# A change to a kernel

A Trainium2 kernel in raw Bass. Each change is traced through the code before it is run; then its result is given, and at the end why.

## The inputs

From the reference program:

~~~python
D_MODEL = 1024
BATCH = 1
SEQ = 512
DEPTH = 2
CTX_LEN = 256
GRID_W = 64
N_MIXERS = 2
N_CONV_LAYERS = (DEPTH + 1) // 2
N_RET_LAYERS = DEPTH // 2
CONV_WIDTH = 31
RET_HEADS = 4
RET_DK = D_MODEL // RET_HEADS
RET_DV = D_MODEL // RET_HEADS
RET_QK = RET_HEADS * RET_DK
RET_V = RET_HEADS * RET_DV
RET_IN = 2 * RET_QK + 3 * RET_V
RET_CHUNK = 128
FFN_DIM = ((8 * D_MODEL // 3 + 127) // 128) * 128
FFN_CONV_WIDTH = 3
ROPE_BASE = 10000.0
NORM_EPS = 1e-6
GN_EPS = 1e-5
kernel_name = "hybrid_conformer_retention_dit"
_drawn_inputs = setup_inputs
def setup_inputs(seed: int = 0) -> dict:
    key = jax.random.key(seed)
    ks = jax.random.split(key, 32)
    f32 = jnp.float32
    d, f = D_MODEL, FFN_DIM
    na, nb = N_CONV_LAYERS, N_RET_LAYERS
    def nrm(k, shape, scale):
        return jax.random.normal(k, shape, f32) * scale
    base_decay = jnp.asarray(np.log(-np.log(1.0 - 2.0 ** (-5.0 - np.arange(RET_HEADS)))), dtype=f32)
    return {
        "x": nrm(ks[0], (BATCH, SEQ, d), 1.0),
        "c": nrm(ks[1], (BATCH, d), 1.0),
        "ctx": nrm(ks[2], (BATCH, CTX_LEN, d), 1.0),
        "c_ctx": nrm(ks[3], (d,), 1.0),
        "ada_w": nrm(ks[4], (DEPTH, d, 6 * d), 0.5 * d ** -0.5),
        "ada_b": nrm(ks[5], (DEPTH, 6 * d), 0.01),
        "norm1_g": 1.0 + nrm(ks[6], (DEPTH, d), 0.02),
        "norm2_g": 1.0 + nrm(ks[7], (DEPTH, d), 0.02),
        "conv_pw1_w": nrm(ks[8], (na, d, 2 * d), d ** -0.5),
        "conv_pw1_b": nrm(ks[9], (na, 2 * d), 0.01),
        "conv_dw_w": nrm(ks[10], (na, CONV_WIDTH, d), CONV_WIDTH ** -0.5),
        "conv_dw_b": nrm(ks[11], (na, d), 0.01),
        "conv_ln_g": 1.0 + nrm(ks[12], (na, d), 0.02),
        "conv_ln_b": nrm(ks[13], (na, d), 0.01),
        "conv_pw2_w": nrm(ks[14], (na, d, d), d ** -0.5),
        "conv_pw2_b": nrm(ks[15], (na, d), 0.01),
        "ret_w_in": nrm(ks[16], (nb, d, RET_IN), d ** -0.5),
        "ret_w_out": nrm(ks[17], (nb, RET_V, d), RET_V ** -0.5),
        "ret_decay_f": base_decay[None, :] + nrm(ks[18], (nb, RET_HEADS), 0.01),
        "ret_decay_b": base_decay[None, :] + nrm(ks[19], (nb, RET_HEADS), 0.01),
        "ret_gn_f": 1.0 + nrm(ks[20], (nb, RET_V), 0.02),
        "ret_gn_b": 1.0 + nrm(ks[21], (nb, RET_V), 0.02),
        "ffn_w_in": nrm(ks[22], (DEPTH, d, 2 * f), d ** -0.5),
        "ffn_dw_w": nrm(ks[23], (DEPTH, FFN_CONV_WIDTH, f), FFN_CONV_WIDTH ** -0.5),
        "ffn_dw_b": nrm(ks[24], (DEPTH, f), 0.01),
        "ffn_w_out": nrm(ks[25], (DEPTH, f, d), f ** -0.5),
        "final_g": 1.0 + nrm(ks[26], (d,), 0.02),
    }
def setup_inputs(seed=0):
    import zlib
    import numpy as np
    out = dict(_drawn_inputs(seed))
    spreads = {}
    factors = {'ada_b': 2.978,
     'norm1_g': 5.068,
     'norm2_g': 6.264,
     'conv_pw1_b': 8.0,
     'conv_dw_b': 8.0,
     'conv_ln_g': 8.0,
     'conv_ln_b': 8.0,
     'conv_pw2_b': 8.0,
     'ret_gn_f': 8.0,
     'ret_gn_b': 8.0,
     'ffn_dw_b': 8.0,
     'final_g': 2.792}
    for name, (base, spread) in spreads.items():
        noise = np.random.default_rng([zlib.crc32(name.encode()), seed]).standard_normal(out[name].shape)
        drawn = base * np.exp(spread * noise) if base else spread * noise
        out[name] = __import__('jax').numpy.asarray(drawn.astype(out[name].dtype))
    for name, factor in factors.items():
        out[name] = (out[name] * factor).astype(out[name].dtype)
    return out
~~~

## The kernel

This version passes the check below. Parts that the changes do not touch are left out, as marked.

~~~python
from contextlib import ExitStack
import concourse.bass as bass
from concourse import mybir
F32 = mybir.dt.float32
F32R = mybir.dt.float32r
ALU = mybir.AluOpType
ACT = mybir.ActivationFunctionType
ds = bass.ds
P = 128
D = 1024
KT = D // P
LAT, CTX = 512, 256
TOK = LAT + CTX
LT, CT = LAT // P, CTX // P
PART = CTX
DEPTH = 2
# ... lines 17 to 32 left out
RING = 4
# ... lines 34 to 47 left out
S_XT = 0
S_PW1 = S_XT + 12
# ... lines 50 to 79 left out
DW_W = 256
FFN_DW_W = 512
GROUP = 4
FIRST_GROUPS = [0, 2, 1, 3]
# ... lines 84 to 91 left out
def backbone(nc, x, c, ctx_tok, c_ctx, ada_w, ada_b, norm1_g, norm2_g, pw1_w, pw1_b, dw_w, dw_b, ln_g, ln_b,
             pw2_w, pw2_b, ret_w_in, ret_w_out, decay_f, decay_b, gn_f, gn_b, ffn_w_in, ffn_dw_w, ffn_dw_b,
             ffn_w_out, final_g, eye, ages, tri_low, tri_up, rope_row, rope_col, token_cols, out):
    with ExitStack() as stack:
        def sb(name, shape, dt=F32, where=stack):
            return where.enter_context(nc.sbuf_tensor(name, shape, dt))
        def sem(name):
            return stack.enter_context(nc.semaphore(name))
        X = sb("X", [P, KT, TOK])
        H_hi = sb("H_hi", [P, KT, TOK], F32R)
        H_lo = sb("H_lo", [P, KT, TOK], F32R)
        w_raw = sb("w_raw", [P, RING, KT * P])
        w_hi = sb("w_hi", [P, RING, KT * P], F32R)
        w_lo = sb("w_lo", [P, RING, KT * P], F32R)
        rstd = sb("rstd", [P, TOK])
        sq = sb("sq", [P, 2, TOK])
        tmp = sb("tmp", [P, 2, TOK])
        par = sb("par", [P, 768])
        ident = sb("ident", [P, P])
        mean_of = sb("mean_of", [P, P])
        eps = sb("eps", [P, 2])
        silu_c = sb("silu_c", [P, KT, 32])
        mod = sb("mod", [P, DEPTH, 48, 2])
        gain = sb("gain", [P, DEPTH, 2, KT, 2])
# ... lines 116 to 141 left out
        with ExitStack() as ph:
            mid_hi = sb("mid_hi", [P, 8, TOK], F32R, ph)
            mid_lo = sb("mid_lo", [P, 8, TOK], F32R, ph)
            m32 = sb("m32", [P, 2, TOK], F32, ph)
# ... lines 146 to 160 left out
        flat_tmp, flat_sq = (a[:].rearrange("p a b -> p (a b)") for a in (tmp, sq))
        upad = [flat_tmp[:, 0:PADW], flat_sq[:, 0:PADW]]
# ... lines 163 to 170 left out
        def ada_row(m):
# ... lines 172 to 174 left out
            return flat_tmp[:, 2 * TOK - GROUP * P:] if beside else ada_row0[:]
        ada_tail = w_raw[:, 2:4, :].rearrange("p s n -> p (s n)").rearrange("p (k n) -> p k n", n=GROUP * P)
# ... lines 177 to 185 left out
        kctx = q_dec.rearrange("p a b -> p (a b)").rearrange("p (d t v) -> p d t v", d=2, t=CT)
        vctx = rot.rearrange("p (t v) -> p t v", t=CT)
        xin = conv[:, :, :].rearrange("p a b -> p (a b)")[:, 0:6 * D].rearrange("p (t d) -> p t d", t=6)
        prow = tmp[:, :, :].rearrange("p a b -> p (a b)")[:, 0:768].rearrange("p (a b) -> p a b", b=P)
        otok = w_raw[:]
# ... lines 191 to 199 stand in the diff
        slot_read = [sem("slot_read0"), sem("slot_read1")]
        par_rows = sem("par_rows")
        tap_rows = sem("tap_rows")
        consts_in = sem("consts_in")
        eye_in = sem("eye_in")
        ages_in = sem("ages_in")
        tokens_in = [sem("tokens_in0"), sem("tokens_in1"), sem("tokens_in2")]
        ada_first_in = [sem(f"ada_first_in{g}") for g in range(4)]
# ... lines 208 to 210 left out
        filled = sem("filled")
        par_T = sem("par_T")
        par_ready = sem("par_ready")
# ... lines 214 to 225 left out
        diag_ready = sem("diag_ready")
        rows_ready = sem("rows_ready")
        xn_ready = sem("xn_ready")
# ... lines 229 to 290 left out
        LATS, CTXS = slice(0, LAT), slice(LAT, TOK)
        FIRST_CTX = [ps[:, 2, 0:CTX], ps[:, 6, 0:CTX]]
        def part(t):
            return slice(t * PART, (t + 1) * PART)
        def groups(both):
            return [(0, LATS), (1, CTXS)] if both else [(0, LATS)]
# ... lines 297 to 311 left out
        def xg(t, j):
            if t:
                return X[:, j, CTXS]
            return m32[:, j // 3, (j % 3) * PART:(j % 3 + 1) * PART] if j < 6 else sq[:, j - 6, CTXS]
# ... lines 316 to 320 left out
            return (PRODS - 2) * b + n - (1 if n < ACT_EVEN else 2)
        def xn(j, cols=slice(0, TOK)):
            return conv[:, j, cols]
        block = stack.enter_context(nc.Block())
        def load_first(eng, m, half):
            rows = slice(half * D // 2, (half + 1) * D // 2)
# ... lines 327 to 332 stand in the diff
                    (C_COL, 8, c.rearrange("b (t p) -> (b t) p", p=P)),
                    (C_COL + 8, 8, c_ctx.rearrange("(t p) -> t p", p=P)),
                    (0, 96, ada_b.rearrange("l (t p) -> (l t) p", p=P)),
                    (NORM1, 16, norm1_g.rearrange("l (t p) -> (l t) p", p=P)),
                    (NORM2, 16, norm2_g.rearrange("l (t p) -> (l t) p", p=P)),
                    (PW1_B, 16, pw1_b.rearrange("l (t p) -> (l t) p", p=P)),
# ... lines 339 to 346 left out
                    (FFN_DW_W, 66, ffn_dw_w[0].rearrange("k (t p) -> (k t) p", p=P)),
                    (FFN_DW_W + 128, 66, ffn_dw_w[1].rearrange("k (t p) -> (k t) p", p=P))]):
                r0 = lo % P
                sp.dma_start(prow[r0:r0 + rows, lo // P, :], src).then_inc(par_rows if lo < DW_W else tap_rows, 16)
                if n == 0:
                    sp.dma_start(ident[:], eye).then_inc(eye_in, 16)
            for dst, src in ((rrow[:], rope_row), (rcol[:], rope_col), (tcol[:], token_cols),
                             (decay_log[:, 0:HEADS], decay_f.to_broadcast([P, HEADS])),
                             (decay_log[:, HEADS:], decay_b.to_broadcast([P, HEADS]))):
                sp.dma_start(dst, src).then_inc(consts_in, 16)
            def load(unit, r, src):
                if not (isinstance(unit, int) and unit < RING):
                    sp.wait_ge(lo_ready, unit - (RING - 1))
                k = src.shape[0] // P
                sp.dma_start(w_raw[:, r, 0:k * P].rearrange("p (k n) -> p k n", n=P),
                             src.rearrange("(k p) n -> p k n", p=P)).then_inc(raw_ready[r], 16)
            def load_pairs(first, w, half, n):
# ... lines 364 to 368 left out
                with sp.Fori(0, n // 2) as i:
                    body(i)
            def load_cols(first, w, n):
                with sp.Fori(0, n // 2) as i:
# ... lines 373 to 382 left out
            def load_conv(unit):
                if unit < 2 * KT:
                    col = unit // 2 * P + (1 - unit % 2) * D
                    load(unit, unit % RING, pw1_w[0][:, col:col + P])
                else:
                    col = (unit - 2 * KT) * P
                    load(unit, unit % RING, pw2_w[0][:, col:col + P])
            def load_group(m):
                layer, g = (m % 2, m // 2 - 2 + (4 if m % 2 == 0 else 0)) if m < 20 else (1, m - 12)
                for half in range(2):
                    sp.wait_ge(ada_done, 2 * m - 1 + half)
# ... lines 394 to 402 stand in the diff
            load_group(4)
            for b in range(KT + 2):
                load_conv(2 * b + 4)
                load_conv(2 * b + 5)
                for m in (2 * b + 5, 2 * b + 6):
                    if m < 24:
                        load_group(m)
            load_ffn(FFN0, 0)
            for h in range(HEADS):
                for part in range(5):
                    for u in range(2):
                        unit = 2 * (RET + 5 * h + part) + u
                        load(unit, unit % RING, ret_w_in[0][:, part * D + h * DH + u * P:part * D + h * DH + (u + 1) * P])
            load_cols(RET_OUT, ret_w_out[0], KT // 2)
            load_ffn(FFN1, 1)
            def store(t, c, half):
                tok = (2 * t + c) * P
                sp.dma_start(out[0][tok:tok + P, out_cols(half)], otok[:, 2 * t + c, out_cols(half)]).then_inc(stored, 16)
            for n in range(4):
                sp.wait_ge(out_by_act, n + 1)
                store(0, n % 2, n // 2)
            for half in range(2):
                sp.wait_ge(out_by_act, 4 + half + 1)
                store(1, 0, half)
                sp.wait_ge(out_by_dve, half + 1)
                store(1, 1, half)
            sp.wait_ge(stored, 16 * KT)
        @block.gpsimd
        def _(pool):
            nc.gpsimd.memset(mean_of[:], 1.0 / D).then_inc(filled, 1)
            nc.gpsimd.memset(eps[:, 0:1], NORM_EPS).then_inc(filled, 1)
# ... lines 434 to 444 stand in the diff
            def add_products(b, ns):
                p = b % 2
                for n in ns:
                    at = add_at(b, n)
                    pool.wait_ge(prod_ready, PRODS * b + n + 1)
                    if at:
# ... lines 451 to 455 left out
            def finish_rows(b):
# ... lines 457 to 465 left out
                pool.wait_ge(slot_read[1], S_PW1 // 2 + b + 1)
# ... lines 467 to 478 left out
            for j in range(KT):
                if j < KT - 1:
                    pool.wait_ge(centered, KT + j + 1)
                else:
                    pool.wait_ge(slot_read[0], S_LN // 2 + 1)
                square_centered(1, j)
            pool.wait_ge(slot_read[1], S_LN // 2 + 1)
# ... lines 486 to 502 left out
        def _(pe):
            def mm(o, a, b, first, last):
                return nc.tensor.matmul(o, a, b, start=first, stop=last, skip_group_check=True)
            def slot_free(s, half):
# ... lines 507 to 509 left out
                if not (isinstance(half, int) and half < 1):
                    pe.wait_ge(slot_read[p], half)
            def unit_product(unit, r, kt, src, streams, ready=None, done=unit_done, k0=0, k1=None, first_done=None):
                s_hi, s_lo = src
                pe.wait_ge(lo_ready, unit + 1)
                for n, (o, toks) in enumerate(streams):
                    for k in range(k0, kt if k1 is None else k1):
# ... lines 517 to 519 left out
                        for a, b in ((a_hi, s_hi), (a_hi, s_lo), (a_lo, s_hi)):
                            m = mm(o, a, b[:, k, toks], k == 0 and a is a_hi and b is s_hi, k == kt - 1 and a is a_lo)
# ... lines 522 to 528 left out
            def pair_block(blk, q, s, half, src, both, ready):
                slot_free(s, half)
                for h in range(2):
                    streams = [(slot(s % 2, h), LATS)]
                    if both:
                        streams.append((slot(s % 2, 2)[:, h * CTX:(h + 1) * CTX], CTXS))
                    unit_product(2 * blk + h, 2 * q + h, KT, src, streams, ready)
            def sum_squares(norm, t):
# ... lines 537 to 539 left out
                mm(stat_bank(norm, t), mean_of[:], rstd[:, part(t)], True, True).then_inc(sq_summed, 1)
            def sum_tiles(norm, t, squared, n_at, steps, src):
                for n in range(steps):
                    pe.wait_ge(squared, n_at + n + 1)
                    tiles = src(n)
                    for a, tile in enumerate(tiles):
                        last = n == steps - 1 and a == len(tiles) - 1
                        m = mm(stat_bank(norm, t), mean_of[:], tile, n == 0 and a == 0, last)
                    m.then_inc(sq_summed if n == steps - 1 else stat_used, 1)
            def first_two(blk, s, kt, src, both, ready):
                streams = [[(ps[:, u, :], LATS)] + ([(FIRST_CTX[u], CTXS)] if both else []) for u in range(2)]
# ... lines 551 to 565 left out
            def part_slot_free(s, n):
                if n < 2:
                    slot_free(s + n, None)
                elif n >= 6:
                    pe.wait_ge(slot_read[(s + n) % 2], (s + n) // 2 - 2)
# ... lines 571 to 581 left out
            def retention_out(blk, s, norm):
                src, early = (y_hi, y_lo), KT - 2
                streams = [[(ps[:, OUT_BANK[u], :], LATS)] for u in range(FULL)]
# ... lines 585 to 596 left out
            def out_phase_norm(blk, s, kt, src, both, ready, norm):
                first_two(blk, s, kt, src, both, ready)
                for u in range(2, FULL):
                    slot_free(s + u, None)
                    streams = [(slot((s + u) % 2, 0), LATS)] + \
                        ([(slot((s + u) % 2, 2)[:, 0:CTX], CTXS)] if both else [])
# ... lines 603 to 611 left out
            def token_sums(t, tiles):
                bank = 6 + (PARTS_BEFORE[5] + t) % 2
                for c in range(2):
                    for n, tile in enumerate(tiles):
                        m = mm(ps[:, bank, c:c + 1], tile[:, t * PART + c * P:t * PART + (c + 1) * P], mean_of[:, 0:1],
                               n == 0, n == len(tiles) - 1)
                m.then_inc(sq_summed, 1)
            def last_out_phase(blk, s, kt, src, ready):
                first_two(blk, s, kt, src, False, ready)
                for u in range(2, FULL):
                    slot_free(s + u, None)
                    unit_product(2 * blk + u, u, kt, src, [(slot((s + u) % 2, 0), LATS)], ready)
                unit, s = 2 * blk + FULL, s + FULL
                for t in range(2):
                    for i in range(4):
# ... lines 627 to 629 left out
                        elif n >= 6:
                            pe.wait_ge(slot_read[(s + n) % 2], (s + n) // 2)
                        unit_product(unit + i, i, kt, src, [(last_slot(s, n), part(t))], None, unit_done if t else part_done)
                        if n == 4:
# ... lines 634 to 636 left out
                            for k in (2, 3):
                                pe.wait_ge(slot_read[(s + k) % 2], (s + k) // 2 + 1)
# ... lines 639 to 652 left out
            def ada_products(m):
# ... lines 654 to 656 left out
                for half in range(2):
                    if first:
                        pe.wait_ge(ada_first_in[m], 32)
# ... lines 660 to 662 left out
                    for k in range(KT // 2):
                        o = mm(ps[32 * k:32 * k + 32, 6, :], silu_c[:, half * (KT // 2) + k, :], w[:, k, :],
# ... lines 665 to 685 left out
            token_transposes(1)
            def par_transposes(blocks, bank):
                for n, (j, rows) in enumerate(blocks):
                    m = nc.tensor.transpose(ps[:, bank, n * P:n * P + rows], prow[0:rows, j, :], ident[0:rows, 0:rows])
                m.then_inc(par_T, 1)
# ... lines 691 to 706 stand in the diff
                streams = [(slot(0, 1 - h), LATS), (ps[:, 2 if h else 5, 0:CTX], CTXS)]
                unit_product(h, h, KT, (H_hi, H_lo), streams, (h0_lo_ready, 0), unit_done if k1 == KT else None, k0, k1,
                             value_lat_done if h and k1 == KT else None)
            for p in range(2):
                pe.wait_ge(slot_read[p], S_PW1 // 2)
# ... lines 712 to 715 left out
            pe.wait_ge(par_ready, 2)
# ... lines 717 to 726 left out
            def pw1_body(i):
                for q in range(2):
# ... lines 729 to 731 left out
                    for h in range(2):
                        if h == 0:
                            pe.wait_ge(sig_ready, b)
                        else:
                            pe.wait_ge(slot_read[0], b + S_PW1 // 2)
                        unit_product(4 * i + (2 * q + h), 2 * q + h, KT, (H_hi, H_lo),
                                     [(slot(0, 1 - h), LATS), (ps[:, 2 if h else 5, 0:CTX], CTXS)],
# ... lines 739 to 749 left out
            for j in range(KT):
# ... lines 751 to 756 left out
                mm(slot(0, 0), mean_of[:], conv[:, j, 0:LAT], j == 0, j == KT - 1)
                m = mm(slot(0, 2)[:, 0:CTX], mean_of[:], conv[:, j, CTX_OUT:OUTW], j == 0, j == KT - 1)
# ... lines 759 to 765 left out
            for t in range(3):
                for i in range(4):
# ... lines 768 to 771 left out
                    if n == 1:
                        pe.wait_ge(slot_read[1], S_LN // 2 + 1)
# ... lines 774 to 779 left out
            def ffn(blk, s, layer, both):
# ... lines 781 to 784 left out
                for q, t in order:
                    if t == 0:
                        slot_free(s + q, None)
                    for h in range(2):
                        o = slot(q, 2)[:, h * CTX:(h + 1) * CTX] if t == 2 else slot(q, h)[:, part(t)]
# ... lines 790 to 795 left out
                for c_no, n in enumerate(CHUNKS):
# ... lines 797 to 802 left out
                    elif layer == DEPTH - 1:
# ... lines 804 to 810 left out
            def token_major(blk, streams):
                u0 = 2 * blk % RING
                pe.wait_ge(lo_ready, 2 * blk + 2)
                for o, t0 in streams:
                    for k in range(KT):
                        b_hi, b_lo = (w[:, u0:u0 + 2, k * P:(k + 1) * P] for w in (w_hi, w_lo))
                        a_hi, a_lo = (a[:, k, t0:t0 + P] for a in H2)
                        mm(o, a_hi, b_hi, k == 0, False)
                        mm(o, a_hi, b_lo, False, False)
                        m = mm(o, a_lo, b_hi, False, k == KT - 1)
# ... lines 821 to 831 left out
            def context_state(h, s):
                slot_free(s + 3, None)
                pe.wait_ge(slot_read[0], (s + 2) // 2 + 1)
                for d in range(2):
                    for f in range(2):
                        for t in range(CT):
                            m = mm(ps[:, 3 + d, f * DH:(f + 1) * DH], kctx[:, d, t, f * P:(f + 1) * P], vctx[:, t, :],
# ... lines 839 to 841 left out
            for h in range(HEADS):
                blk, s = RET + 5 * h, S_RET + HEAD_USES * h
                slot_free(s, None)
                for t in range(1 if h else 2):
                    for u in range(2):
                        toks = LATS if h else part(t)
# ... lines 848 to 858 left out
                for u in range(2):
                    unit_product(2 * blk + u, (2 * blk + u) % RING, KT, H2, [(slot(1, u), LATS)], None,
# ... lines 861 to 868 left out
                for j in range(LT):
# ... lines 870 to 874 left out
                    for f in range(2):
                        m = mm(ps[:, 6 + j % 2, :], kT[:, f, j * P:(j + 1) * P], qT[:, f, :], f == 0, f == 1)
# ... lines 877 to 879 left out
                for d in range(2):
# ... lines 881 to 886 left out
                    for i in range(LT):
                        o = ps[:, 3 + i // 2, (i % 2) * DH:(i % 2 + 1) * DH]
                        js = range(0, i + 1) if d == 0 else range(i, LT)
                        for n, j in enumerate(js):
                            at = sum((LT - a) if d == 0 else (a + 1) for a in range(j)) + (i - j if d == 0 else i)
                            mm(o, scores[:, d, at * P:(at + 1) * P], V[:, j, :], n == 0, False)
                        for f in range(2):
                            m = mm(o, (q_dec if d == 0 else kT)[:, f, i * P:(i + 1) * P], state[:, d, f, :], False, f == 1)
                    m.then_inc(score_done, 1)
            retention_out(RET_OUT, S_RET_OUT, 4)
            ffn(FFN1, S_FFN1, 1, False)
        @block.scalar
        def _(act):
            A = nc.scalar.activation
            def split_hi(unit, r):
# ... lines 902 to 908 stand in the diff
            def split_hi_at(base, i, off):
# ... lines 910 to 916 stand in the diff
                return ps[:, 3 * p + b, :]
            def square(norm, u, w, t=None):
                cols = slice(0, w) if t is None else part(t)
                n = sq_count(norm, u, t)
                if u >= FULL and t is not None and u - 2 < FULL and norm != 2:
                    act.wait_ge(ssq_ready, add_count(norm, u - 2))
                elif u >= 3:
                    act.wait_ge(ssq_ready, add_count(norm, u - 2, t))
                A((rstd if u == 0 else sq[:, u % 2])[:, cols], X[:, u, cols], ACT.Square).then_inc(sq_ready, 1)
# ... lines 926 to 928 left out
            def norm_hi(norm, t, tiles):
# ... lines 930 to 937 left out
                for n, j in enumerate(tiles):
# ... lines 939 to 943 left out
                    A(b, b, ACT.Silu, scale=par[:, LN_G + j:LN_G + j + 1], bias=par[:, LN_B + j:LN_B + j + 1]) \
# ... lines 945 to 958 left out
            act.wait_ge(filled, 4)
            for s in range(S_PW1):
                t, jj = s // 4, s % 4
                if s == 8:
                    act.wait_ge(par_ready, 1)
                    for v in range(2):
                        A(silu_c[:, :, v], par[:, C_COL + 8 * v:C_COL + 8 * v + 8], ACT.Silu).then_inc(silu_c_ready, 1)
                act.wait_ge(xT_done, s + 1)
                A(X[:, 2 * jj:2 * jj + 2, part(t)], bank(s % 2, 0).rearrange("p (a n) -> p a n", a=2), ACT.Copy) \
                    .then_inc(slot_read[s % 2], 1)
# ... lines 969 to 973 left out
            def first_hi(j):
                act.wait_ge(mod_ready, 2 if j < KT // 2 else 4)
                act.wait_ge(xn_ready, j + 1)
                for m, toks in groups(True):
                    a = A(H_hi[:, j, toks], xn(j, toks), ACT.Identity, scale=gain[:, 0, 0, j, m:m + 1],
# ... lines 979 to 989 left out
            def products(b, ns):
                for n in ns:
                    odd = n >= ACT_EVEN
                    j = n - ACT_EVEN if odd else DVE_EVEN + n
                    col = DW_W + KT * (2 * j + (1 if odd else 0)) + b
                    w = par[:, col:col + 1]
# ... lines 996 to 1003 left out
                    if n == ACT_EVEN:
                        a = A(dst, frm, ACT.Identity, scale=w, bias=par[:, DW_B + b:DW_B + b + 1])
# ... lines 1006 to 1008 left out
            def gates(b):
                act.wait_ge(unit_done, 2 * b + 1)
                if b:
                    act.wait_ge(slot_read[0], S_PW1 // 2 + b)
                bias = par[:, PW1_B + KT + b:PW1_B + KT + b + 1]
                A(rstd[:, LATS], bank(0, 1), ACT.Sigmoid, bias=bias)
                A(rstd[:, CTXS], ps[:, 5, 0:CTX], ACT.Sigmoid, bias=bias).then_inc(sig_ready, 1)
# ... lines 1016 to 1018 left out
            for b in range(KT):
                act.wait_ge(slot_read[0], S_PW1 // 2 + b + 1)
# ... lines 1021 to 1043 left out
            A(rstd[:, part(2)], bank(0, 2)[:, 0:PART], ACT.Copy).then_inc(slot_read[1], 1)
# ... lines 1045 to 1049 left out
            def gated(p, both, gates, bias=None, lat=None, ctx=None):
# ... lines 1051 to 1057 left out
                a.then_inc(slot_read[p], 1)
            def gated_part(p, b, t, gates, bias=None):
                A(tmp[:, p, part(t)], bank(p, b)[:, 0:PART], ACT.Identity, scale=gates[t // 2],
                  bias=0.0 if bias is None else bias[t // 2]).then_inc(slot_read[p], 1)
# ... lines 1062 to 1130 left out
            def last_out_phase(blk, s, x_at):
# ... lines 1132 to 1142 left out
                for t in range(2):
                    for i in range(4):
                        u, e = FULL + i, FULL + 4 * t + i
                        last = t == 1 and i == 3
                        if not last:
# ... lines 1148 to 1153 left out
                            A(tmp[:, p, part(t)], last_slot(s + FULL, 4 * t + i), ACT.Identity, scale=gate[u], bias=0.0) \
                                .then_inc(slot_read[p], 1)
# ... lines 1156 to 1174 left out
            def ffn(blk, s, layer, both, x_at):
                f = 0
                for c_no, n in enumerate(CHUNKS):
                    act.wait_ge(x_updated, x_at)
                    def pairs(i):
                        for q in range(2):
# ... lines 1181 to 1194 left out
                            act.wait_ge(slot_read[q], i + (s // 2 + 1))
# ... lines 1196 to 1221 left out
            for h in range(HEADS):
# ... lines 1223 to 1242 left out
                A(vctx.rearrange("p a b -> p (a b)"), ps[:, 2, :], ACT.Copy).then_inc(slot_read[0], 1)
# ... lines 1244 to 1246 left out
                A(state[:].rearrange("p d f v -> p (d f v)"), ps[:, 3:5, :].rearrange("p a b -> p (a b)"),
                  ACT.Copy).then_inc(slot_read[1], 1)
# ... lines 1249 to 1251 left out
                for d in range(2):
# ... lines 1253 to 1255 left out
                    A(gate.rearrange("p a b -> p (a b)"), ps[:, 0:2, :].rearrange("p a b -> p (a b)"), ACT.Silu) \
                        .then_inc(slot_read[0], 1)
# ... lines 1258 to 1269 left out
        def _(dve):
# ... lines 1271 to 1291 left out
            def norm_scale(norm, t, tiles):
                for j in tiles:
# ... lines 1294 to 1298 left out
                    else:
                        layer, half, m = modulation_of(norm, t)
                        o = v.scalar_tensor_tensor(b, X[:, j, part(t)], gain[:, layer, half, j, m:m + 1], rstd[:, part(t)],
# ... lines 1302 to 1320 left out
            def ada_sum(m, layer, g):
                dve.wait_ge(ada_T, m + 1)
                v.tensor_reduce(mod[:, layer, GROUP * g:GROUP * (g + 1), :],
                                ps[:, 7, :].rearrange("p (t j c) -> p t c j", j=4, c=32)[:, :, 0:2, :],
                                mybir.AxisListType.X, ALU.add).then_inc(mod_sum, 1)
            def modulation(m, layer, t0, t1, at):
                dve.wait_ge(mod_sum, m + 1)
                v.tensor_tensor(mod[:, layer, t0:t1, :], mod[:, layer, t0:t1, :],
                                two(par[:, ADA_B + 48 * layer + t0:ADA_B + 48 * layer + t1]), ALU.add) \
# ... lines 1330 to 1332 left out
                for sub, (col, g) in enumerate(((8, NORM1), (32, NORM2))):
                    if t0 <= col < t1:
                        v.scalar_tensor_tensor(gain[:, layer, sub], mod[:, layer, col:col + KT, :], 1.0,
                                               two(par[:, g + KT * layer:g + KT * (layer + 1)]), ALU.add, ALU.mult) \
                            .then_inc(mod_ready, 1)
            def first_modulation(m, half):
                dve.wait_ge(mod_sum, m)
                js = slice(half * GROUP, (half + 1) * GROUP)
                rows = par[:, ADA_B:ADA_B + 2 * KT].rearrange("p (a j) -> p a j", a=2)[:, :, js]
                cols = mod[:, 0, 0:2 * KT, :].rearrange("p (a j) c -> p a j c", a=2)[:, :, js, :]
                v.tensor_tensor(cols, cols, rows.unsqueeze(3).to_broadcast([P, 2, GROUP, 2]), ALU.add).then_inc(mod_ready, 1)
                dve.wait_ge(mod_ready, 2 * half + 1)
                v.scalar_tensor_tensor(gain[:, 0, 0, js, :], mod[:, 0, KT + half * GROUP:KT + (half + 1) * GROUP, :], 1.0,
                                       two(par[:, NORM1 + half * GROUP:NORM1 + (half + 1) * GROUP]), ALU.add, ALU.mult) \
                    .then_inc(mod_ready, 1)
                dve.wait_ge(mod_ready, 2 * half + 2)
            def first_shifted(j):
                if j >= 4:
                    dve.wait_ge(h0_lo_ready, j - 3)
                for m, toks in groups(True):
                    o = v.tensor_scalar(norm_buf[j % 4][:, toks], xn(j, toks), gain[:, 0, 0, j, m:m + 1],
# ... lines 1354 to 1360 left out
            def first_tiles(js):
                first_shifted(js[0])
                for a, j in enumerate(js):
                    if a + 1 < len(js):
                        first_shifted(js[a + 1])
                    first_lo(j)
            for t in range(6):
                if t % 2 == 0:
                    dve.wait_ge(tokens_in[t // 2], 32)
                if t == 4:
                    dve.wait_ge(par_T, 1)
                    v.tensor_copy(par[:, 0:244], ps[:, 6, 0:244]).then_inc(par_ready, 1)
# ... lines 1373 to 1382 left out
            v.tensor_tensor(tok_mv[:, :, 1], tok_mv[:, :, 1], tok_rstd[:], ALU.add).then_inc(tok_var, 1)
            dve.wait_ge(tok_std, 1)
            v.reciprocal(tok_rstd[:], tok_rstd[:]).then_inc(tok_rstd_ready, 1)
            dve.wait_ge(tok_rstd_ready, 1)
            dve.wait_ge(eye_in, 16)
            for t in range(6):
# ... lines 1389 to 1414 stand in the diff
            first_modulation(4, 1)
            first_tiles(range(KT // 2, KT))
            split_lo(3, 3)
            dve.wait_ge(h0_lo_ready, KT)
            for b in upad:
                for lo, hi in ((0, PAD // 2), (PAD // 2 + LAT // 2, CTX_PAD // 2), (CTX_PAD // 2 + CTX // 2, PHASE + 1)):
                    o = v.memset(b.rearrange("p (f m) -> p f m", f=2)[:, :, lo:hi], 0.0)
            o.then_inc(padded, 1)
            pairs = par[:, DW_W:DW_W + 2 * ODD_TAPS * KT].rearrange("p (j f b) -> p j f b", f=2, b=KT)
            v.tensor_tensor(sum_w[:, 0:ODD_TAPS * KT].rearrange("p (j b) -> p j b", b=KT), pairs[:, :, 0, :], pairs[:, :, 1, :],
                            ALU.add).then_inc(sum_w_ready, 1)
            v.tensor_scalar(sum_w[:, ODD_TAPS * KT:], par[:, DW_B:DW_B + KT], 2.0, None, ALU.mult).then_inc(sum_w_ready, 1)
# ... lines 1427 to 1430 left out
            def sum_tap(b, j):
# ... lines 1432 to 1434 left out
                else:
                    w = par[:, DW_W + KT * 2 * j + b:DW_W + KT * 2 * j + b + 1]
# ... lines 1437 to 1443 left out
                else:
                    if b >= 2:
                        dve.wait_ge(conv_ready, b - 1)
                    v.scalar_tensor_tensor(tap_sum[:, b % 2, :], frm, w, sum_acc, ALU.mult, ALU.add)                         .then_inc(slot_read[1], 1)
                    dve.wait_ge(slot_read[1], S_PW1 // 2 + b + 1)
            def even_tap(b, j):
                frm = even_in(b, j, HALF + 1)
                w = par[:, DW_W + KT * 2 * j + b:DW_W + KT * 2 * j + b + 1]
# ... lines 1452 to 1463 left out
            def taps(b, js):
                for j in js:
# ... lines 1466 to 1468 left out
            for b in range(KT):
# ... lines 1470 to 1474 left out
                bias = par[:, PW1_B + b:PW1_B + b + 1]
                ctx_v = bank(0, 2)[:, 0:CTX]
# ... lines 1477 to 1481 left out
                v.scalar_tensor_tensor(out_phases(PAD, LAT), in_phases(bank(0, 0)), bias, in_phases(rstd[:, LATS]),
                                       ALU.add, ALU.mult)
                dve.wait_ge(unit_done, 2 * b + 2)
                v.scalar_tensor_tensor(out_phases(CTX_PAD, CTX), in_phases(ctx_v), bias, in_phases(rstd[:, CTXS]),
                                       ALU.add, ALU.mult).then_inc(slot_read[0], 1)
                dve.wait_ge(slot_read[0], S_PW1 // 2 + b + 1)
# ... lines 1488 to 1492 left out
                ada_sum(4 + 2 * b, 0, 4 + b)
# ... lines 1494 to 1497 left out
                ada_sum(5 + 2 * b, 1, b)
# ... lines 1499 to 1502 left out
            def last_rows(b):
# ... lines 1504 to 1506 left out
                for n in range(LAST_ODD):
                    j = ODD_TAPS - LAST_ODD + n
                    col = DW_W + KT * (2 * j + 1) + b
                    if n:
                        dve.wait_ge(last_row, n)
                    v.scalar_tensor_tensor(row, odd_in(b, j, HALF), par[:, col:col + 1], row, ALU.mult, ALU.add) \
# ... lines 1513 to 1524 left out
            def center(t):
                for j in range(KT):
                    last = j == KT - 1
                    mean = bank(0, 0)[:, part(t)]
                    v.tensor_tensor(conv_part(j, t), conv_part(j, t), mean, ALU.subtract) \
                        .then_inc(slot_read[0] if last and t else centered, 1)
# ... lines 1531 to 1539 left out
            dve.wait_ge(slot_read[0], S_LN // 2 + 1)
            recip(1, 1)
            def residual(s, x_at, i, u, both, col):
                w = TOK if both else LAT
                p = (s + u) % 2
                if isinstance(i, int) and i == 0:
                    dve.wait_ge(slot_read[p], (s + u) // 2 + 1)
                else:
                    dve.wait_ge(slot_read[p], 2 * i + ((s + u) // 2 + 1))
# ... lines 1549 to 1552 left out
            def residual_part(s, x_at, e, u, t):
                p = (s + e) % 2
                dve.wait_ge(slot_read[p], (s + e) // 2 + 1)
                v.tensor_tensor(X[:, u, part(t)], X[:, u, part(t)], tmp[:, p, part(t)], ALU.add).then_inc(x_updated, 1)
# ... lines 1557 to 1601 left out
            def last_out_phase(blk, s, x_at):
# ... lines 1603 to 1611 left out
                for t in range(2):
                    for i in range(4):
# ... lines 1614 to 1618 left out
                        if t and i == 3:
                            dve.wait_ge(unit_done, 2 * blk + KT)
                            v.scalar_tensor_tensor(X[:, u, part(t)], last_slot(s + FULL, 4 * t + i), mod[:, 1, 40 + u, 0:1],
                                                   X[:, u, part(t)], ALU.mult, ALU.add).then_inc(x_updated, 1)
# ... lines 1623 to 1662 left out
            def ffn(blk, s, layer, both, x_at):
# ... lines 1664 to 1666 left out
                for c_no, n in enumerate(CHUNKS):
                    def pairs(i):
                        for q in range(2):
# ... lines 1670 to 1688 left out
                            o.then_inc(slot_read[q], 1)
# ... lines 1690 to 1712 left out
            def rotate(p, dst, scale, n, frees=None):
                for f in range(2):
# ... lines 1715 to 1723 left out
                    for a in range(2):
                        to, frm = slice(64 * a, 64 * a + 64), slice(64 - 64 * a, 128 - 64 * a)
                        o = v.scalar_tensor_tensor(grid(rot, to), grid(src, frm), scale, cs[1][to], ALU.mult, ALU.mult)
                        if f == 1 and a == 1 and frees is not None:
                            o.then_inc(slot_read[p], 1)
                            dve.wait_ge(slot_read[p], frees)
# ... lines 1730 to 1738 left out
            for h in range(HEADS):
# ... lines 1740 to 1775 left out
                o.then_inc(slot_read[1], 1)
# ... lines 1777 to 1793 left out
                for d in range(2):
# ... lines 1795 to 1801 left out
                    dve.wait_ge(slot_read[0], (s + 4 + 2 * d) // 2 + 1)
# ... lines 1803 to 1823 left out
                    o.then_inc(slot_read[1], 1)
                    dve.wait_ge(slot_read[1], (s + 5 + 2 * d) // 2 + 1)
# ... lines 1826 to 1838 left out
def shape_constants():
# ... lines 1840 to 1848 left out
    col = np.stack([p, p + LAT - P, CTX - 1 - p, CTX - 1 - P - p, p, p + P], axis=1).astype(f)
# ... lines 1850 to 1872 left out
~~~

## The check

Each version is built for the chip and then run in the instruction-level simulator with its race detector on. The run must end, and the outputs must be finite and agree with the reference within bounds. A version can fail by a data race, a semaphore race, a deadlock, NaN or inf, wrong values, a read of memory that it has not written, or a refusal by the build. The simulator fills memory that was never written with NaN and refuses most reads of bytes that still belong to an earlier tile. The race detector takes semaphore waits and drains, with what follows from them, as order. Queue order serves between TensorE's matmuls and transposes, except in the row-tile case below; on another engine it does not order a compute instruction's write after an earlier compute instruction's read, whatever the distance. It also counts as data races, when nothing orders them, two engines on one PSUM bank and 32-partition quadrant, reads included; two matmuls from different row tiles of one tiling mode into one bank and quadrant; and two Pool instructions in which different Q7 cores both read or both write the same 16 partitions, the cores being counted from each operand's start partition. A wait on an engine's compute instruction covers its earlier compute instructions. Most reads of SBUF or PSUM bytes last written under another tensor's name are refused, padding included.

## Change 1, to the kernel above

~~~diff
--- before.py
+++ after.py
@@ -191,9 +191,10 @@
         out_rstd = tok_rstd[:, 0:LT]
         tok_std_row = tok_st[:, 0, 0, 0:1]
         ps = stack.enter_context(nc.psum_tensor("ps", [P, 8, 512], F32))
-        rstd_rows = ps[:, 4:6, :].rearrange("p a b -> p (a b)")[:, 0:TOK]
+        rstd_rows = ps[:, 3:5, :].rearrange("p a b -> p (a b)")[:, 0:TOK]
         sum_acc, even_acc = ps[:, 3, 0:HALF], ps[:, 4, 0:HALF + 1]
         raw_ready = [sem(f"raw_ready{r}") for r in range(RING)]
+        first_raw = [sem("first_raw0"), sem("first_raw1")]
         hi_ready = sem("hi_ready")
         lo_ready = sem("lo_ready")
         unit_done = sem("unit_done")
@@ -327,6 +328,8 @@
             g = FIRST_GROUPS[m]
             eng.dma_start(ada_first[m][half], ada_w[0][rows, g * GROUP * P:(g + 1) * GROUP * P]
                           .rearrange("(k p) n -> p k n", p=P)).then_inc(ada_first_in[m], 16)
+        def raw_loads(unit):
+            return unit // RING + (0 if unit % RING < 2 else 1)
         @block.sync
         def _(sp):
             for n, (lo, rows, src) in enumerate([
@@ -394,9 +397,6 @@
                     rows = slice(half * D // 2, (half + 1) * D // 2)
                     sp.dma_start(ada[:, half], ada_w[layer][rows, g * GROUP * P:(g + 1) * GROUP * P]
                                  .rearrange("(k p) n -> p k n", p=P)).then_inc(ada_in[half], 16)
-            sp.wait_ge(ada_first_in[0], 32)
-            load_conv(0)
-            load_conv(1)
             sp.wait_ge(ada_done, 6)
             load_conv(2)
             load_conv(3)
@@ -434,11 +434,17 @@
             nc.gpsimd.memset(eps[:, 1:2], GN_EPS).then_inc(filled, 1)
             nc.gpsimd.memset(silu_c[:], 0.0).then_inc(filled, 1)
             pool.wait_ge(tokens_in[0], 32)
+            def load_gate_or_value(unit):
+                col = (1 - unit) * D
+                pool.dma_start(w_raw[:, unit, :].rearrange("p (k n) -> p k n", n=P),
+                               pw1_w[0][:, col:col + P].rearrange("(k p) n -> p k n", p=P)).then_inc(first_raw[unit], 16)
             for m in range(2):
                 for half in range(2):
                     load_first(pool, m, half)
+            load_gate_or_value(0)
             for half in range(2):
                 load_first(pool, 2, half)
+            load_gate_or_value(1)
             for half in range(2):
                 pool.wait_ge(ada_done, 1 + half)
                 load_first(pool, 3, half)
@@ -691,16 +697,17 @@
             pe.wait_ge(par_rows, 16 * 12)
             par_transposes([(0, 128), (1, 116)], 6)
             token_transposes(2)
-            pe.wait_ge(filled, 4)
-            pe.wait_ge(diag_ready, 1)
-            mm(ps[:, 4, :], mean_of[:], flat_sq[:, LATS], True, True)
-            mm(ps[:, 5, 0:CTX], mean_of[:], flat_sq[:, CTXS], True, True).then_inc(rows_ready, 1)
             pe.wait_ge(silu_c_ready, 2)
             pe.wait_ge(par_ready, 1)
             ada_products(0)
             pe.wait_ge(tap_rows, 16 * 4)
             par_transposes([(2, 128), (3, 120), (4, 66), (5, 66)], 1)
             ada_transposes(0)
+            pe.wait_ge(filled, 4)
+            pe.wait_ge(diag_ready, 1)
+            pe.wait_ge(slot_read[1], S_PW1 // 2)
+            mm(ps[:, 3, :], mean_of[:], flat_sq[:, LATS], True, True)
+            mm(ps[:, 4, 0:CTX], mean_of[:], flat_sq[:, CTXS], True, True).then_inc(rows_ready, 1)
             ada_products(1)
             ada_transposes(1)
             def first_block(h, k0, k1):
@@ -902,7 +909,10 @@
                 if isinstance(unit, int):
                     if unit >= UNITS:
                         return
-                    act.wait_ge(raw_ready[r], 16 * (unit // RING + 1))
+                    if unit < 2:
+                        act.wait_ge(first_raw[unit], 16)
+                    else:
+                        act.wait_ge(raw_ready[r], 16 * raw_loads(unit))
                     if unit >= RING:
                         act.wait_ge(unit_done, unit - (RING - 1))
                 A(w_hi[:, r, :], w_raw[:, r, :], ACT.Copy).then_inc(hi_ready, 1)
@@ -910,7 +920,7 @@
                 unit = base + off
                 if isinstance(i, int):
                     return split_hi(unit + 4 * i, unit % RING)
-                act.wait_ge(raw_ready[unit % RING], 16 * i + 16 * (unit // RING + 1))
+                act.wait_ge(raw_ready[unit % RING], 16 * i + 16 * raw_loads(unit))
                 act.wait_ge(unit_done, 4 * i + (unit - (RING - 1)))
                 A(w_hi[:, unit % RING, :], w_raw[:, unit % RING, :], ACT.Copy).then_inc(hi_ready, 1)
             def bank(p, b):
@@ -1389,26 +1399,28 @@
                 o = v.tensor_scalar(flat_sq[:, t * P:(t + 1) * P], ident[:], tok_rstd[:, t:t + 1], float(D),
                                     ALU.mult, ALU.mult)
             o.then_inc(diag_ready, 1)
+            dve.wait_ge(par_T, 2)
+            v.tensor_copy(par[:, 256:504], ps[:, 1, 0:248])
+            for layer in range(DEPTH):
+                o = v.tensor_copy(par[:, FFN_DW_W + P * layer:FFN_DW_W + P * layer + 66],
+                                  ps[:, 1, 256 + P * layer:256 + P * layer + 66])
+            o.then_inc(par_ready, 1)
+            ada_sum(0, 0, FIRST_GROUPS[0])
             for p in range(2):
                 dve.wait_ge(slot_read[p], S_PW1 // 2)
             dve.wait_ge(rows_ready, 1)
-            for j in range(KT):
-                v.tensor_tensor(xn(j), X[:, j, :], rstd_rows, ALU.mult).then_inc(xn_ready, 1)
-                if j == 5:
-                    dve.wait_ge(par_T, 2)
-                    v.tensor_copy(par[:, 256:504], ps[:, 1, 0:248])
-                    for layer in range(DEPTH):
-                        o = v.tensor_copy(par[:, FFN_DW_W + P * layer:FFN_DW_W + P * layer + 66],
-                                          ps[:, 1, 256 + P * layer:256 + P * layer + 66])
-                    o.then_inc(par_ready, 1)
-            dve.wait_ge(xn_ready, KT)
+            def normed_rows(js):
+                for j in js:
+                    v.tensor_tensor(xn(j), X[:, j, :], rstd_rows, ALU.mult).then_inc(xn_ready, 1)
+                dve.wait_ge(xn_ready, js[-1] + 1)
+            normed_rows(range(KT // 2))
             dve.wait_ge(par_ready, 2)
-            ada_sum(0, 0, FIRST_GROUPS[0])
             ada_sum(1, 0, FIRST_GROUPS[1])
             first_modulation(2, 0)
             split_lo(0, 0)
             first_tiles(range(KT // 2))
             split_lo(1, 1)
+            normed_rows(range(KT // 2, KT))
             ada_sum(2, 0, FIRST_GROUPS[2])
             split_lo(2, 2)
             ada_sum(3, 0, FIRST_GROUPS[3])
~~~

### Trace

1. The diff, hunk by hunk.
- `rstd_rows` moves from PSUM banks 4-5 to banks 3-4. Two semaphores `first_raw` are added.
- `raw_loads(unit)` gives the number of counted loads of a ring slot.
- Sync loses `wait_ge(ada_first_in[0], 32)`, `load_conv(0)` and `load_conv(1)`.
- Pool gains `load_gate_or_value(0)` and `(1)`, which write `w_raw[:, 0]` and `w_raw[:, 1]`.
- TensorE issues the row matmuls after `ada_transposes(0)`, into `ps[:, 3]` and `ps[:, 4, 0:CTX]`, with an added wait `slot_read[1] >= S_PW1 // 2`.
- Scalar waits on `first_raw` or on `16 * raw_loads(unit)`.
- Vector moves the `par` copy and `ada_sum(0)` ahead of the rows. `xn` is made in two halves, the second after `split_lo(1, 1)`.

2. Row range. Banks 3 and 4 are contiguous, and columns 0:768 cover all of bank 3 plus 256 of bank 4. The two matmuls write 512 and 256 columns, one bank each, with start and stop both True. Every column that Vector reads has been written.

3. Is bank 3 still being read when the matmul writes it? The Scalar evacuation reads `bank(s % 2, 0)`, which is bank 0 or bank 3. S_PW1 = 12, so odd s (1, 3, ..., 11) gives six increments of `slot_read[1]`. The new `pe.wait_ge(slot_read[1], S_PW1 // 2)` demands 6, hence the last bank 3 read is complete. The old target did not need this wait. Bank 4 shows no earlier user: transposes use 0 and 3, `par` uses 6 and 1, and ada uses 6 and 7.

4. The rows now live until `normed_rows(range(4, 8))`, past `first_tiles(0..3)`. Which banks does TensorE write meanwhile? `first_block` h=0 uses `slot(0, 1)` (bank 1) and `ps[:, 5]`; h=1 uses bank 0 and `ps[:, 2]`. The ada work uses 6 and 7. Under the old placement, bank 5 would have met the h=0 context product while Vector still read rows; moving to 3-4 removes that. Scalar `gates` read banks 1 and 5. The next printed users of 3 and 4 are `sum_acc` and `even_acc`, written on Vector after `dve.wait_ge(xn_ready, 8)`, so the write after read has a semaphore as well as queue order. Lines 712-715 and 717-726 are left out; the printed calls place nothing in 3 or 4 there.

5. Bank 1. `par_transposes` writes it and increments par_T to 2; Vector waits 2 and copies. `first_block(0)` overwrites bank 1, but `unit_product` first waits `lo_ready >= 1`. That comes from `split_lo(0, 0)`, which stands after `dve.wait_ge(par_ready, 2)`. Order holds through that chain.

6. `filled` wait moved later on TensorE. `ada_products(0)` reads all 32 columns of `silu_c`, most of them memset by Pool. Is the memset ordered? Scalar does `act.wait_ge(filled, 4)` before its Silu writes, and Pool has exactly four memset increments (`mean_of`, two `eps`, `silu_c`). TensorE waits `silu_c_ready >= 2`, which carries that. `mean_of` is read by the row matmul after its own `filled` wait. Nothing printed on TensorE between the old and new places reads `mean_of`.

7. Cycle check. TensorE: `par_ready 1`, ada_products(0), `tap_rows 64`, par_transposes, ada_transposes(0), `diag_ready`, rows, ada_products(1), ada_transposes(1). Vector: par copy 1, statistics, `tok_std`, diag, par_T 2, copy, `ada_T 1`, slot_read, rows_ready. Vector's par_T 2 and ada_T 1 come from TensorE work ahead of rows, and none of that needs the diag from Vector. ada_transposes(1) reuses bank 7, which Vector reads in `ada_sum(0)`; that sum now runs before `rows_ready`, so a wait for mod_sum 1 can be met. The Scalar ada-row copy is unprinted, but in the old order ada_products(0) came after diag, so the Scalar square root for `tok_std` had to precede that copy. The new TensorE order no longer asks that, though the row matmuls now stand behind `ada_transposes(0)`, which needs that copy. Likely no cycle follows.

8. Could `ada_sum(0)` race over `mod`? It writes groups 0:4 of layer 0 and increments mod_sum to 1; `ada_sum(1)` makes 2; `first_modulation(2, 0)` waits 2. The increments keep their order on one engine.

9. `xn` halves. The first trips j=0..3 raise xn_ready to 4, then comes `wait_ge(xn_ready, 4)`. `first_tiles(range(4))` reads `xn(0..3)` only. Trips j=4..7 raise it to 8 and wait 8. Scalar `first_hi(j)` waits `xn_ready >= j + 1`, and j >= 4 also needs mod_ready 4, produced by `first_modulation(4, 1)` after the second half on Vector. Does Vector block before the second half on a Scalar tile j >= 4? Up to that point it needs the hi parts of tiles 0..3 and of units 0 and 1. In the old code those same waits stood before `first_modulation(4, 1)`, so Scalar had to supply them without mod_ready 4.

10. Do the `norm_buf` writes damage anything that the second half reads? Its definition is left out. In the old code `norm_buf` was written for j=0..3 while `xn(4..7)` and `X` were live, so overlap with either would already have destroyed data; X is needed by the residual. If it lies in `sq`, the diag there was consumed by the matmuls behind `rows_ready`; if in `tmp`, `prow` was consumed before par_T 2. The second half reads only X and PSUM.

11. Is `flat_sq` intact until the later matmul? The printed Vector code after diag writes only `par` and `mod` before `rows_ready`. Scalar lines 969-973 are left out; the printed alternative for an ada row is `flat_tmp[:, 1024:]` or `ada_row0`, neither being `sq`.

12. Ring loads. Pool unit 0: `col = (1 - 0) * D` = D, as `load_conv(0)` gave; unit 1: 0, the same. KT * P = 1024 columns per slot, fp32 to fp32, legal on the Pool queue. The removed wait on `ada_first_in[0]` proved arrival only, not a read, so it could not have protected an alias of slots 0-1; no printed earlier user of them exists. Each load has its own semaphore and a full 16.

13. Counts. Slots 0 and 1: unit 4 is the first `raw_ready[0]` load, `raw_loads(4)` = 1, 16. Unit 5: 1. Unit 2: 0 + 1 = 1. Unit 6: 2. Middle unit 41: slot 1, 10, with loads 5, 9, ..., 41 numbering ten. In the symbolic form `16 * i + 16 * raw_loads(unit)`, adding 4 per trip adds one load. Both printed waits are changed. Unit 4's load waits `lo_ready >= 1`, which follows Scalar's `first_raw[0]` wait, so the two DMAs on slot 0 are ordered.

14. Vector reads `w_raw` in `split_lo` (body left out), presumably after hi_ready, which carries the `first_raw` wait. A `raw_ready` wait in an unprinted line would be off by 16 for slots 0-1; none is printed.

15. Weighing. No fault was followed to an end. The riskiest new access is the row matmul into bank 3, which the transposes used; `pe.wait_ge(slot_read[1], S_PW1 // 2)` closes it. Next is the long life of the rows, closed by banks 3-4 being outside the first block's banks. Remaining risk lies in the unprinted lines. The forecast is a pass.

Verdict before the run: it passes the check (chance of passing: 87 in 100).

### Result

The version passed the check. It also gave the right result on a Trainium2 chip.

## Why change 1 passed

A near version failed with a data race:

~~~text
PsumBankConflict: PSUM bank conflict (core 0): DVE READ(ps) and the earlier PE WRITE(ps) both use PSUM bank 5, partitions 0-31, and nothing orders them: the earlier instruction is PE instruction #92 and engine DVE is only synchronized with PE instructions through #80.
Prior Instruction I-1462 :  PE Matmult out=[dt.float32@ps_set+2560:[[4096, 128], [1, 256]]] in=[dt.float32r@H_hi_set+1280:[[6144, 128], [1, 256]], dt.float32r@w_lo_set+128:[[4096, 128], [1, 128]]] start_tensor_calc=False stop_tensor_calc=False tile_size=(128, 128) tile_position=(0, 0) 
[cut]
~~~

From that version to this one (the hunks that bear on the fault; 4 others are left out):

~~~diff
--- before.py
+++ after.py
@@ -192,7 +192,8 @@
         tok_std_row = tok_st[:, 0, 0, 0:1]
         ps = stack.enter_context(nc.psum_tensor("ps", [P, 8, 512], F32))
-        rstd_rows = ps[:, 4:6, :].rearrange("p a b -> p (a b)")[:, 0:TOK]
+        rstd_rows = ps[:, 3:5, :].rearrange("p a b -> p (a b)")[:, 0:TOK]
         sum_acc, even_acc = ps[:, 3, 0:HALF], ps[:, 4, 0:HALF + 1]
         raw_ready = [sem(f"raw_ready{r}") for r in range(RING)]
+        first_raw = [sem("first_raw0"), sem("first_raw1")]
         hi_ready = sem("hi_ready")
         lo_ready = sem("lo_ready")
@@ -703,6 +706,7 @@
             pe.wait_ge(filled, 4)
             pe.wait_ge(diag_ready, 1)
-            mm(ps[:, 4, :], mean_of[:], flat_sq[:, LATS], True, True)
-            mm(ps[:, 5, 0:CTX], mean_of[:], flat_sq[:, CTXS], True, True).then_inc(rows_ready, 1)
+            pe.wait_ge(slot_read[1], S_PW1 // 2)
+            mm(ps[:, 3, :], mean_of[:], flat_sq[:, LATS], True, True)
+            mm(ps[:, 4, 0:CTX], mean_of[:], flat_sq[:, CTXS], True, True).then_inc(rows_ready, 1)
             ada_products(1)
             ada_transposes(1)
~~~

The easiest place to break was the longer life of `rstd_rows`. Vector now runs `normed_rows(range(KT // 2, KT))` after `split_lo(0, 0)`, `first_tiles(range(KT // 2))` and `split_lo(1, 1)`, so TensorE may already be in the first block, whose h = 0 context product goes to `ps[:, 2 if h else 5, 0:CTX]`, bank 5.

`ps[:, 3:5, :]` keeps the rows out of that block's banks: 1 and 5 for h = 0, 0 and 2 for h = 1. The added `pe.wait_ge(slot_read[1], S_PW1 // 2)` waits for six Scalar evacuations of bank 3 before the row matmul overwrites it.

The near version kept the rows in `ps[:, 4:6, :]`. Its message names a TensorE write at `ps_set+2560`, 256 columns: 2560 / 512 is bank 5. The operands `H_hi_set+1280` (768 + 512, so k = 1, context) and `w_lo_set+128` (slot 0, k = 1) match unit 0. The Vector read is likely the `rstd_rows` operand of a second-half `normed_rows`.

The rule is in the message and in the Trainium skill's PSUM page: two engines on one bank and quadrant must be ordered, reads included. In the kernel before the change all eight row products preceded `split_lo(0, 0)`, and `pe.wait_ge(lo_ready, unit + 1)` held the block back.

Whether the near version's shared `raw_ready` would fail alone is not run.

The trace in hindsight. The forecast was right. Step 4 decided it: it listed the first block's banks and said that in the old placement bank 5 "would have met the h=0 context product while Vector still read rows", which is the near version's message. Step 3 closed the other new overlap with six evacuations of bank 3. One detail of step 8 is wrong: with g = 0, `GROUP * g:GROUP * (g + 1)` selects tiles 0:4 of `mod`, which is group 0 alone and not "groups 0:4"; nothing in the forecast rests on it. Recounted: `raw_loads` gives 1, 1, 1, 2 and 10 for units 2, 4, 5, 6 and 41.

Step 14 rests on a guess, "presumably after hi_ready". Steps 4, 7, 10 and 11 lean in part on left-out lines: the other users of banks 3 and 4, the Scalar copy of the ada row, the place of `norm_buf`, and Scalar work between the transposes and the rows. The pass settles these doubts for the simulator, and the correct chip result is separate evidence.

To carry over. When a change makes a PSUM value live past the point that releases another engine's matmuls, list every bank those matmuls write, and check both that the value lies outside them and that its new banks' last readers are waited for.
